# A change to a kernel

A Trainium2 kernel in Tile. Each change is traced through the code before it is run; then its result is given, and at the end why.

## The inputs

From the reference program:

~~~python
D_MODEL = 1024
BATCH = 1
SEQ = 256
DEPTH = 1
MEM_LEN = 256
GDN_HEADS = 4
GDN_DK = 128
GDN_DV = 128
GDN_CONV = 4
GDN_CHUNK = 64
SB_HEADS = 8
SB_DH = 64
SB_QBLOCK = 128
MEM_HEADS = 4
MEM_DH = 128
N_BRANCHES = 3
N_EXPERTS = 32
TOP_K = 4
D_FF = D_MODEL
SWIGLU_LIMIT = 7.0
SWIGLU_ALPHA = 1.702
MOE_BLOCK = 128
LN_EPS = 1e-5
NORM_EPS = 1e-6
DEEPNORM_ALPHA = (2 * DEPTH) ** 0.25
DEEPNORM_BETA = (8 * DEPTH) ** -0.25
GDN_QK = GDN_HEADS * GDN_DK
GDN_V = GDN_HEADS * GDN_DV
SB_W = SB_HEADS * SB_DH
MEM_W = MEM_HEADS * MEM_DH
GDN_CONV_CH = 2 * GDN_QK + GDN_V
IN_SIZES = (GDN_QK, GDN_QK, GDN_V, GDN_V, GDN_HEADS, GDN_HEADS, SB_W, SB_W, SB_W, MEM_W, N_BRANCHES * D_MODEL)
D_IN = sum(IN_SIZES)
kernel_name = 'hybrid_gdn_stickbreak_memxattn_moe_deepnorm'
_drawn_inputs = setup_inputs
def setup_inputs(seed: int = 0) -> dict:
    key = jax.random.key(seed)
    ks = jax.random.split(key, 24)
    f32 = jnp.float32
    nrm = lambda k, shape, scale: jax.random.normal(k, shape, f32) * scale
    dt = jnp.exp(jax.random.uniform(ks[5], (DEPTH, GDN_HEADS), f32, np.log(1e-3), np.log(1e-1)))
    return {
        'x': nrm(ks[0], (BATCH, SEQ, D_MODEL), 1.0),
        'mem': nrm(ks[1], (BATCH, MEM_LEN, D_MODEL), 1.0),
        'w_in': nrm(ks[2], (DEPTH, D_MODEL, D_IN), D_MODEL ** -0.5),
        'w_conv': nrm(ks[3], (DEPTH, GDN_CONV, GDN_CONV_CH), GDN_CONV ** -0.5),
        'a_log': jnp.log(jax.random.uniform(ks[4], (DEPTH, GDN_HEADS), f32, 1.0, 16.0)),
        'dt_bias': dt + jnp.log(-jnp.expm1(-dt)),
        'gdn_norm_w': 1.0 + nrm(ks[6], (DEPTH, GDN_DV), 0.01),
        'w_mem_kv': nrm(ks[7], (DEPTH, D_MODEL, 2 * MEM_W), D_MODEL ** -0.5),
        'w_p_gdn': nrm(ks[8], (DEPTH, GDN_V, D_MODEL), GDN_V ** -0.5),
        'w_p_sb': nrm(ks[9], (DEPTH, SB_W, D_MODEL), SB_W ** -0.5),
        'w_p_mem': nrm(ks[10], (DEPTH, MEM_W, D_MODEL), MEM_W ** -0.5),
        'w_o': nrm(ks[11], (DEPTH, D_MODEL, D_MODEL), D_MODEL ** -0.5 * DEEPNORM_BETA),
        'ln1_g': 1.0 + nrm(ks[12], (DEPTH, D_MODEL), 0.01),
        'ln1_b': nrm(ks[13], (DEPTH, D_MODEL), 0.01),
        'w_router': nrm(ks[14], (DEPTH, D_MODEL, N_EXPERTS), D_MODEL ** -0.5),
        'b_router': nrm(ks[15], (DEPTH, N_EXPERTS), 0.01),
        'w_gate_up': nrm(ks[16], (DEPTH, N_EXPERTS, D_MODEL, 2 * D_FF), D_MODEL ** -0.5),
        'b_gate_up': nrm(ks[17], (DEPTH, N_EXPERTS, 2 * D_FF), 0.01),
        'w_down': nrm(ks[18], (DEPTH, N_EXPERTS, D_FF, D_MODEL), D_FF ** -0.5 * DEEPNORM_BETA),
        'b_down': nrm(ks[19], (DEPTH, N_EXPERTS, D_MODEL), 0.01),
        'ln2_g': 1.0 + nrm(ks[20], (DEPTH, D_MODEL), 0.01),
        'ln2_b': nrm(ks[21], (DEPTH, D_MODEL), 0.01),
    }
def setup_inputs(seed=0):
    import zlib
    import numpy as np
    out = dict(_drawn_inputs(seed))
    spreads = {}
    factors = {'gdn_norm_w': 31.833,
     'ln1_g': 9.48,
     'ln1_b': 17.524,
     'b_router': 37.821,
     'b_gate_up': 21.418,
     'b_down': 41.865,
     'ln2_g': 200.0,
     'ln2_b': 191.577,
     'mem': 3.528,
     'w_mem_kv': 3.499,
     'w_p_mem': 3.706}
    for name, (base, spread) in spreads.items():
        noise = np.random.default_rng([zlib.crc32(name.encode()), seed]).standard_normal(out[name].shape)
        drawn = base * np.exp(spread * noise) if base else spread * noise
        out[name] = jnp.asarray(drawn.astype(out[name].dtype))
    for name, factor in factors.items():
        out[name] = (out[name] * factor).astype(out[name].dtype)
    return out
~~~

## The kernel

This version passes the check below. Parts that the changes do not touch are left out, as marked.

~~~python
import math
from contextlib import ExitStack
import concourse.bass as bass
import concourse.tile as tile
from concourse import mybir
from concourse._compat import with_exitstack
F32 = mybir.dt.float32
F32R = mybir.dt.float32r
I32 = mybir.dt.int32
U32 = mybir.dt.uint32
AF = mybir.ActivationFunctionType
OP = mybir.AluOpType
AX = mybir.AxisListType
PSUM = bass.MemoryType.PSUM
P = 128
T = 256
D = 1024
KT = D // P
NE = 32
CAP = 64
NRAW, NHL, NA, NB, XB, IFAT, LPP, Y1, Y2, Y3, SG, MG = 3, 3, 4, 3, 1, 23, 1, 3, 3, 3, 4, 2
ALPHA = 2 ** 0.25
NEG = -1.0e30
def bcast_rows(ap, n=P):
    return bass.AP(tensor=ap.tensor, offset=ap.offset, ap=[[0, n]] + [list(a) for a in ap.ap])
@with_exitstack
def tile_layer(ctx, tc, x, xT, memT, w_in, w_convT, a_log, dt_bias, gdn_norm_w, w_mem_kv, w_p_gdn, w_p_sb,
# ... lines 28 to 31 left out
    def dump(name, t):
        if name in dbg:
            nc.gpsimd.dma_start(dbg[name], t)
    const = ctx.enter_context(tc.tile_pool(name="const", bufs=1))
    mo = ctx.enter_context(tc.tile_pool(name="moec", bufs=1))
    smal = ctx.enter_context(tc.tile_pool(name="smal", bufs=2))
    wraw = ctx.enter_context(tc.tile_pool(name="wraw", bufs=1))
    def ctile(shape, name, dt=F32, pool=const, tag=None, padded=None):
        return pool.tile(shape, dt, name=name, tag=tag or name, padded_shape=padded)
    V = {}
    phase = {"load": None, "ops": []}
    def order(later, earlier):
        tc.add_manual_dep(later.ins, earlier.ins.name,
                          mybir.DependencyInfo(mybir.DependencyClass.NoSync, mybir.DependencyReason.DATA),
                          reason="activation table phase")
    def table(name):
        ld = nc.scalar.preload_act_table_set(name)
        for o in phase["ops"]:
            order(ld, o)
        phase["load"], phase["ops"] = ld, [ld]
    def act(out, in_, func, **kw):
        o = nc.scalar.activation(out, in_, func, **kw)
        if phase["load"] is not None:
            order(o, phase["load"])
            phase["ops"].append(o)
        return o
    lp = ctx.enter_context(tc.tile_pool(name="lp", bufs=1))
    whl = ctx.enter_context(tc.tile_pool(name="whl", bufs=1))
    gdn = ctx.enter_context(ExitStack())
    sv_pool = gdn.enter_context(tc.tile_pool(name="solvep", bufs=1, side="right"))
    wk1 = gdn.enter_context(tc.tile_pool(name="attnw1", bufs=1, side="right"))
    attn = ctx.enter_context(ExitStack())
    sbz = attn.enter_context(tc.tile_pool(name="sbz", bufs=2))
    wk = attn.enter_context(tc.tile_pool(name="attnw", bufs=1))
    tmp = attn.enter_context(tc.tile_pool(name="attnt", bufs=3))
    sbp = attn.enter_context(tc.tile_pool(name="sbp", bufs=2))
    ac = attn.enter_context(tc.tile_pool(name="attnc", bufs=1))
    used = {}
    def turn(pool, tag, n, shape, name, dt=F32, **kw):
        i = used.get(tag, 0)
        used[tag] = i + 1
        return pool.tile(shape, dt, name=name, tag=f"{tag}{i % n}", **kw)
    class Piece:
        def __init__(self, src, name, by="c", load=True):
            _, self.k, self.c = src.shape
            self.name, self.by, self.parts = name, by, []
            raw = turn(wraw, "raw", NRAW, [P, 2048], name)
            self.raw = raw[:, :self.k * self.c].rearrange("p (k c) -> p k c", c=self.c)
            if load:
                nc.sync.dma_start(self.raw, src)
        def split(self):
            h = len(self.parts)
            n = 1 if self.by == "all" else 2
            k, c = (self.k, self.c // n) if self.by != "k" else (self.k // n, self.c)
            src = self.raw[:, :, c * h:c * h + c] if self.by != "k" else self.raw[:, k * h:k * h + k, :]
            hl = turn(whl, "hl", NHL, [P, 2, k, c], f"{self.name}s{h}", F32R, padded_shape=[P, 2, k, 1024 // k])
            nc.scalar.copy(hl[:, 0], src)
            V["split"] = nc.vector.tensor_tensor(hl[:, 1], src, hl[:, 0].bitcast(F32), OP.subtract)
            self.parts.append(hl)
        def cols(self, k, c0, c1):
            if self.by == "k":
                hl, k = self.parts[k * 2 // self.k], k % (self.k // 2)
            elif self.by == "c":
                h = c0 * 2 // self.c
                hl, c0, c1 = self.parts[h], c0 - h * self.c // 2, c1 - h * self.c // 2
            else:
                hl = self.parts[0]
            return hl[:, 0, k, c0:c1], hl[:, 1, k, c0:c1]
    def kview(w):
        return w.rearrange("(k p) c -> p k c", p=P)
    def split_to(src, hi, lo, name, nsplit, eng):
        raw = turn(wraw, "raw", NRAW, [P, 2048], name).rearrange("p (k c) -> p k c", c=T)
        st = KT // nsplit
        for q in range(nsplit):
            ks = slice(q * st, (q + 1) * st)
            eng.dma_start(raw[:, ks], src[:, ks])
            nc.scalar.copy(hi[:, ks], raw[:, ks])
            nc.vector.tensor_tensor(lo[:, ks], raw[:, ks], hi[:, ks].bitcast(F32), OP.subtract)
    def split_ps(ps, hi, lo):
        nc.scalar.copy(hi, ps)
        nc.vector.tensor_tensor(lo, ps, hi.bitcast(F32), OP.subtract)
    xh = ctile([P, KT, T], "xh", F32R, pool=lp)
    xl = ctile([P, KT, T], "xl", F32R, pool=lp)
    X = (xh, xl)
# ... lines 116 to 133 left out
    def select(m, pats):
        nc.gpsimd.memset(m, 1.0)
        for pat, base, cm, op in pats:
            v = m.rearrange("p (a b) -> p a b", b=pat[1][1]) if len(pat) == 2 else m
            nc.gpsimd.affine_select(out=v, in_=v, pattern=pat, compare_op=op, fill=0.0, base=base,
                                    channel_multiplier=cm)
    def sel_mask(name, pats, pool):
        m = ctile([P, P], name, pool=pool)
        select(m, pats)
        return m
# ... lines 144 to 161 left out
    full = tmp.tile([P, P], F32, name="fulllo", tag="t2", padded_shape=[P, 2 * T])
# ... lines 163 to 167 left out
    def block_mask(name, size):
        lo = [[-size, P // size], [0, size]]
        hi = [[size, P // size], [0, size]]
        return sel_mask(name, [(lo, 0, 1, OP.is_ge), (hi, size - 1, -1, OP.is_ge)], ac)
# ... lines 172 to 177 left out
    def chunks(name, full):
        m = ctile([P, 64], name, pool=ac)
        nc.gpsimd.tensor_tensor(m, full[:, 0:64], full[:, 64:P], OP.add)
        return m
# ... lines 182 to 187 left out
    def ccol(val, name, pool=ac):
        t = ctile([P, 1], name, pool=pool)
        nc.gpsimd.memset(t, val)
        return t
# ... lines 192 to 195 left out
    psm = pmms.enter_context(tc.tile_pool(name="psm", bufs=3, space=PSUM))
    pss = pmms.enter_context(tc.tile_pool(name="pss", bufs=3, space=PSUM))
    def pmm(name):
        return psm.tile([P, 512], F32, name=name, tag="mm")
    def psl(name):
        return pss.tile([P, 512], F32, name=name, tag="sm")
    def tmp2(name):
        return tmp.tile([P, 2, T], F32, name=name, tag="t2")
    def acc3(out, lh, rh, n):
        i = 0
        for k in range(n):
            (ah, al), (bh, bl) = lh(k), rh(k)
            for a, b in ((ah, bh), (al, bh), (ah, bl)):
                nc.tensor.matmul(out, a, b, start=(i == 0), stop=(i == 3 * n - 1))
                i += 1
            if k % 4 == 3:
                yield
    def proj_T(xs, evac, name, n=KT, nm=2):
        def run(w):
            for g in range(nm // 2):
                ps = pmm(f"ps_{name}{g}")
                for j in range(2):
                    m = 2 * g + j
                    yield from acc3(ps[:, j * T:(j + 1) * T], lambda k: w.cols(k, m * P, m * P + P),
                                    lambda k: (xs[0][:, k, :], xs[1][:, k, :]), n)
                evac(g, ps)
        return run
    def proj_tok(xs, name, pc):
        def run(w):
            if pc == 0:
                V[name] = ctile([P, 2, 512], name, pool=wk, tag={"mv": "B"}.get(name))
            ps = pmm(f"ps_{name}{pc}")
            for i in range(2):
                tsl = slice(i * P, (i + 1) * P)
                yield from acc3(ps[:, i * T:(i + 1) * T], lambda k: (xs[0][:, k, tsl], xs[1][:, k, tsl]),
                                lambda k: w.cols(k, 0, 256), KT)
            nc.scalar.copy(V[name][:, :, 256 * pc:256 * pc + 256], ps.rearrange("p (i c) -> p i c", i=2))
        return run
    def evac_to(dst, pc):
        def f(g, ps):
            nc.scalar.copy(dst[:, 2 * pc:2 * pc + 2, :].rearrange("p a b -> p (a b)"), ps)
        return f
    def z_evac(pc):
        def f(g, ps):
            if pc == 0:
                V["z"] = ctile([P, 4, T], "z", pool=wk, tag="sv")
            evac_to(V["z"], pc)(g, ps)
        return f
# ... lines 244 to 261 left out
    KQ = ctile([P, 2, 4, 2, P], "KQ", pool=lp, tag="mix")
# ... lines 263 to 266 left out
    ysb = ctile([P, 2, 4, T], "ysb", F32R, pool=lp)
# ... lines 268 to 270 left out
    def ab_piece(w):
        ps = psl("ps_ab")
        yield from acc3(ps[:, :T], lambda k: w.cols(k, 0, P), lambda k: (xh[:, k, :], xl[:, k, :]), KT)
        V["gabT"] = tmp.tile([P, T], F32, name="gabT", tag="t2", padded_shape=[P, 2 * T])
        nc.vector.tensor_copy(V["gabT"][0:8, :], ps[0:8, :T])
    def ab_post():
        yield
        ps = psl("ps_abt")
        for i in range(2):
            nc.tensor.transpose(ps[:, i * 8:(i + 1) * 8], V["gabT"][0:8, i * P:(i + 1) * P], ident[0:8, 0:8])
        ab3 = ps[:, :16].rearrange("p (i c) -> p i c", i=2)
        act(beta, ab3[:, :, 4:8], AF.Sigmoid)
        nc.vector.tensor_tensor(ga, ab3[:, :, 0:4], dtb[:, None, :].to_broadcast([P, 2, 4]), OP.add)
        yield
    CH = (slice(0, 64), slice(64, 128))
    def bc8(m):
        return m[:, None, :].to_broadcast([P, 8, 64])
    def gdn_chain():
# ... lines 289 to 292 left out
        act(spa, spa, AF.Ln, bias=one_c)
# ... lines 294 to 319 left out
        dbT = tmp.tile([P, 8, 64], F32, name="dbT", tag="t2")
        B = ctile([P, 2, 4, P], "B", pool=wk)
# ... lines 322 to 334 left out
        ps = psl("ps_bb")
# ... lines 336 to 343 left out
        for src, kq, nm in ((ck, 0, "k"), (cq, 1, "q")):
# ... lines 345 to 394 left out
        def mm4(name, lhs, rhs):
            ps = psl(name)
            p3 = ps.rearrange("p (h t) -> p h t", h=4)
            for h in range(4):
                nc.tensor.matmul(p3[:, h, :], lhs[:, h, :], rhs[:, h, :], start=True, stop=True)
            return p3
        def bc4(m):
            return m[:, None, :].to_broadcast([P, 4, P])
        YB = ctile([P, 2, 4, P], "YB", pool=wk1, tag="ck")
        A_ = ctile([P, 2, 4, P], "A", pool=wk1, tag="cq")
        def solve_steps(i):
            def t4(tag):
                return sv_pool.tile([P, 4, P], F32, name=f"{tag}{i}", tag=tag)
            def turned(dst, src, name):
                ps = psl(name)
                p3 = ps.rearrange("p (h t) -> p h t", h=4)
                for h in range(4):
                    nc.tensor.transpose(p3[:, h, :], src[:, h, :], ident)
                nc.scalar.copy(dst, p3)
                return dst
            A = turned(A_[:, i], B[:, i], f"ps_A{i}")
            NB, NA = t4("nB"), t4("nA")
            nc.vector.tensor_tensor(NB, B[:, i], bc4(m8), OP.mult)
            nc.vector.tensor_tensor(NA, A, bc4(m8), OP.mult)
            Y = t4("y0")
# ... lines 420 to 429 left out
            Y = Yn
# ... lines 431 to 433 left out
            Y = Yn
            yield
            for size, tg in ((16, "y1"), (32, "y0"), (64, "")):
                YA = turned(t4("nB"), Y, f"ps_T{size}{i}")
                UA = t4("n2B")
                nc.gpsimd.tensor_tensor(UA, A, bc4(ring[size]), OP.mult)
                G = t4("n2A")
# ... lines 441 to 444 left out
                Y = Yn
# ... lines 446 to 455 left out
        S = None
        for n in range(4):
# ... lines 458 to 462 left out
            else:
# ... lines 464 to 467 left out
                vn = sbp.tile([P, 4, P], F32, name=f"vn{n}", tag="rec", bufs=3)
# ... lines 469 to 477 left out
            if n < 3:
# ... lines 479 to 482 left out
                S2 = sbp.tile([P, 4, P], F32, name=f"S{n}", tag="rec", bufs=3)
# ... lines 484 to 489 left out
                S = S2
# ... lines 491 to 504 left out
    def sb_pair(hp):
        isc = 64 ** -0.5
        z = sbz.tile([P, 2, 384], F32, name=f"z{hp}", tag="z")
# ... lines 508 to 513 left out
        e = sbz.tile([P, 2, 384], F32, name=f"e{hp}", tag="e", bufs=1)
        nc.vector.scalar_tensor_tensor(e, z, -1.0, z, op0=OP.mult, op1=OP.min)
        act(e, e, AF.Exp)
        act(e, e, AF.Ln, bias=one_c)
# ... lines 518 to 522 left out
        spl = sbz.tile([P, 2, 2, 384], F32R, name=f"spl{hp}", tag="spl", bufs=1)
# ... lines 524 to 527 left out
        for _ in range(Y1):
# ... lines 529 to 546 left out
        for _ in range(Y2):
            yield
        py = psl(f"ps_y{hp}")
# ... lines 550 to 556 left out
    def staggered(gens, depth, gap):
        gens, live, wait = list(gens), [], 0
        while gens or live:
            if gens and len(live) < depth and wait <= 0:
                live.append(gens.pop(0))
                wait = gap
# ... lines 563 to 569 left out
    def sb_chain():
        yield from staggered([sb_pair(hp) for hp in range(4)], 2, SG)
        V["sb"] = True
    msc = 128 ** -0.5
    def mem_head(h):
        ps = psl(f"ps_ms{h}")
# ... lines 576 to 578 left out
        mx = sbp.tile([P, 2], F32, name=f"mx{h}", tag="mx")
        nc.vector.tensor_reduce(mx, p3, AX.X, OP.max)
        nc.vector.tensor_scalar(mx, mx, -msc, None, op0=OP.mult)
        sm = sbp.tile([P, 2], F32, name=f"sm{h}", tag="sm")
        pe = sbz.tile([P, 2, T], F32, name=f"pe{h}", tag="z", padded_shape=[P, 2, 384])
# ... lines 584 to 589 left out
        for _ in range(Y3):
# ... lines 591 to 596 left out
        pT = sbz.tile([P, 2, T], F32, name=f"pT{h}", tag="spl", bufs=1, padded_shape=[P, 2, 768])
# ... lines 598 to 601 left out
        py = psl(f"ps_my{h}")
# ... lines 603 to 608 left out
    def mem_chain():
        yield from staggered([mem_head(h) for h in range(4)], 2, MG)
# ... lines 611 to 626 left out
    def gate_tile(key):
        n = 4 * key[0] + 2 * key[1] + key[2]
        if n in (6, 7):
            if n == 6:
                V["gx"] = V["ew"].tile([P, 2, 2, T], F32, name="gate6", tag="xg", bufs=XB)
            return V["gx"][:, n - 6]
        tag, bufs = {4: ("el", 2), 5: ("el", 2), 10: ("el", 2), 11: ("el", 2)}.get(n, ("e3", 3))
        return V["ew"].tile([P, 2, T], F32, name=f"gate{n}", tag=tag, bufs=bufs)
    def gate_evac(key):
        def evac(g, ps):
            gts[key] = gate_tile(key)
            act(gts[key].rearrange("p a b -> p (a b)"), ps, AF.Sigmoid)
        return evac
# ... lines 640 to 655 left out
        def run(w):
            yield from proj_T(V[f"y{b}"], evac, f"p{b}{hb}", n=4, nm=4)(w)
        return run
    l1T = ctile([P, 2, KT], "l1T", pool=mo)
    gW = ctile([P, KT, NE], "gW", pool=mo)
    c1 = ctile([P, NE], "c1", pool=mo)
    c0 = ctile([P, NE], "c0", pool=mo)
    def router_consts():
        ew = V["ew"]
        wr = ew.tile([P, KT, NE], F32, name="wr", tag="g2")
        bW = ew.tile([P, KT, NE], F32, name="bW", tag="g2")
        gbs = ew.tile([P, 2, NE], F32, name="gbs", tag="o_pr", bufs=1)
        brt = ew.tile([P, NE], F32, name="brt", tag="o_oh", bufs=1)
# ... lines 669 to 671 left out
        for _ in range(8):
            yield
        bias, braw = V["bias"], V["braw"]
        nc.scalar.copy(bias, braw)
        nc.vector.tensor_tensor(bias[64:P], braw[64:P], bias[64:P].bitcast(F32), OP.subtract)
        for _ in range(4):
# ... lines 678 to 682 left out
        for _ in range(4):
# ... lines 684 to 698 left out
    G = ctile([P, 2, NE], "G", pool=mo)
    sel = ctile([P, 2, NE], "sel", pool=mo)
    rank = ctile([P, 2, NE], "rank", pool=mo)
    slots = {}
    cnt = [0]
    def wpool_tile(name):
        pool, tag = slots["ring"][cnt[0] % len(slots["ring"])]
        cnt[0] += 1
        return pool.tile([P, 2048], F32, name=name, tag=tag)
    def etile(src, name, n=1):
        t = wpool_tile(name)
        v = t.rearrange("p (a b) -> p a b", b=src.shape[2])
        for a in range(n):
            w = src.shape[1] // n
            nc.sync.dma_start(v[:, a * w:(a + 1) * w], src[:, a * w:(a + 1) * w])
        return t
    def up_piece(e, k, reg=None):
        gu = w_gate_up[e:e + 1] if reg is None else w_gate_up[bass.ds(reg, 1)]
        return etile(gu[:, k * P:(k + 1) * P, :].rearrange("a p c -> p a c"), f"wu{e}_{k}")
    def down_piece(e, k, reg=None):
        dn = w_down[e:e + 1] if reg is None else w_down[bass.ds(reg, 1)]
        return etile(dn[:, k * 2 * P:(k + 1) * 2 * P, :].rearrange("o (a p) c -> p (o a) c", p=P), f"wd{e}_{k}",
                     2 if (e, k) == (nexp - 1, 3) else 1)
    WU, WD = {}, {}
# ... lines 723 to 728 left out
    def load_next():
        dst, fn, e, k = plan.pop(0)
        dst.setdefault(e, []).append(fn(e, k))
    def end_gdn():
        gdn.close()
        V["x1p"] = ctx.enter_context(tc.tile_pool(name="x1p", bufs=1, side="right"))
        wA = ctx.enter_context(tc.tile_pool(name="wA", bufs=1, side="right", reuse_waits="tile"))
        V["x1"] = ctile([P, 2, D], "x1", pool=V["x1p"])
        nc.gpsimd.dma_start(V["x1"], x.rearrange("(i p) d -> p i d", p=P))
        slots["ring"] = [(wA, f"w{i}") for i in range(NA)]
    chains = []
    def start(chain):
        def f():
            chains.append(chain())
        return f
    def drain():
        while chains:
            step()
    def step():
        for c in list(chains):
            try:
                next(c)
            except StopIteration:
                chains.remove(c)
    pieces = []
    def piece(src, name, run, before=None, after=None, **kw):
        pieces.append((src, name, run, before, after, kw))
    def in_cols(c0, n=256):
        return kview(w_in)[:, :, c0:c0 + n]
    for b, (nm, cs) in enumerate((("q", cq), ("k", ck), ("v", cv))):
# ... lines 759 to 761 left out
    def gdn_and_end():
        yield from ab_post()
        table("natural_log_exp_and_others")
        yield from gdn_chain()
        end_gdn()
    piece(in_cols(2048, P), "wab", ab_piece, by="all", after=start(gdn_and_end))
    for nm, cc, dst in (("sq", 2056, sqT), ("sk", 2568, skT)):
# ... lines 769 to 781 left out
    def begin_gates():
# ... lines 783 to 786 left out
        V["mo2"] = mo2 = ctx.enter_context(tc.tile_pool(name="mo2", bufs=1, reuse_waits="tile"))
        V["ew"] = ctx.enter_context(tc.tile_pool(name="ew", bufs=2, reuse_waits="tile"))
        wB = ctx.enter_context(tc.tile_pool(name="wB", bufs=1, reuse_waits="tile"))
# ... lines 790 to 801 left out
        V["bias"] = ctile([P, 3, 512], "bias", F32R, pool=mo2)
        V["brs"] = brs = ctile([P, NE, 2], "brs", pool=mo2)
# ... lines 804 to 806 left out
    def free(*tags):
        slots["ring"] += [(lp, t) for t in tags]
    for pc in range(2):
        piece(in_cols(1536 + 256 * pc), f"wz{pc}", proj_T(X, z_evac(pc), f"z{pc}"), after=begin_gates if pc else None)
    def gate_pieces(b, hb):
        for pc in range(2):
            piece(in_cols(4104 + 1024 * b + 512 * hb + 256 * pc), f"wg{b}{hb}{pc}",
                  proj_T(X, gate_evac((b, hb, pc)), f"g{b}{hb}{pc}"))
    def branch_piece(b, hb, **kw):
        piece(kview((w_p_gdn, w_p_sb, w_p_mem)[b])[:, :, 512 * hb:512 * hb + 512], f"wp{b}{hb}", wp_run(b, hb), **kw)
# ... lines 817 to 827 left out
    branch_piece(2, 1, after=lambda: open_tail())
# ... lines 829 to 833 left out
        src, name, run, before, after, kw = pieces[i]
# ... lines 835 to 845 left out
    def ln_finish(bs, i, name):
        mv = smal.tile([P, 2], F32, name=f"mv{name}{i}", tag="mv")
        nc.vector.bn_aggr(mv, bs)
        rs = smal.tile([P, 3], F32, name=f"rs{name}{i}", tag="rsl")
        nc.vector.tensor_scalar(rs[:, 0:1], mv[:, 1:2], 1e-5, None, op0=OP.add)
        V["pow"] = nc.gpsimd.tensor_tensor(rs[:, 1:2], rs[:, 0:1], mhalf, OP.pow)
        nm = rs[:, 2:3]
        nc.vector.tensor_scalar(nm, mv[:, 0:1], -1.0, None, op0=OP.mult)
        return nm, rs[:, 1:2]
    def open_tail():
        dump("mixT", V["mixT"])
        table("natural_log_exp_and_others")
        V["rT"] = [V["ew"].tile([P, 2, T], F32, name=f"rT{pc}", tag=("e3", "e3", "e3", "el")[pc],
                                bufs=(3, 3, 3, 2)[pc]) for pc in range(4)]
        free("sq", "mix")
    def some_expert_loads(n):
        for _ in range(n):
            if plan and cnt[0] < len(slots["ring"]):
                load_next()
    trans, rmm = [], []
    psr = {}
    def out_transpose(i, pc):
        x1 = V["x1"]
        tsl = slice(i * P, (i + 1) * P)
        pt = psl(f"ps_xt{i}{pc}")
        p3 = pt[:, :T].rearrange("p (k t) -> p k t", k=2)
        for k in range(2):
            nc.tensor.transpose(p3[:, k, :], x1[:, i, (2 * pc + k) * P:(2 * pc + k + 1) * P], ident)
        nc.scalar.copy(V["rT"][pc][:, :, tsl], p3)
        rmm.append((i, pc))
    def logits_mm(i, pc):
        if pc == 0:
            psr[i] = psm.tile([P, 512], F32, name=f"ps_r{i}", tag=f"r{i}", bufs=1)
        for k in (2 * pc, 2 * pc + 1):
            nc.tensor.matmul(psr[i][:, :NE], V["rT"][pc][:, k % 2, i * P:(i + 1) * P], gW[:, k, :], start=(k == 0),
                             stop=(k == KT - 1))
    def out_piece(pc):
        def run(w):
            x1 = V["x1"]
            for i in range(2):
# ... lines 886 to 888 left out
                for _ in acc3(ps, lambda k: (V["mx"][0][:, k, tsl], V["mx"][1][:, k, tsl]), lambda k: w.cols(k, 0, T), KT):
                    yield
                    if half == 0:
                        while rmm:
                            logits_mm(*rmm.pop(0))
                        while trans:
                            out_transpose(*trans.pop(0))
                    half += 1
                v = x1[:, i, T * pc:T * (pc + 1)]
                nc.vector.scalar_tensor_tensor(v, v, ALPHA, ps, op0=OP.mult, op1=OP.add)
                nc.vector.bn_stats(bst[:, i, pc, :], v)
                trans.append((i, pc))
        return run
    for pc in range(4):
        piece(kview(w_o)[:, :, 256 * pc:256 * pc + 256], f"wo{pc}", out_piece(pc), by="k")
    nmr = [None] * 2
    def router():
        while trans:
            while rmm:
                logits_mm(*rmm.pop(0))
            out_transpose(*trans.pop(0))
        nmr[0] = ln_finish(bst[:, 0], 0, "a")
        nmr[1] = ln_finish(bst[:, 1], 1, "a")
        while rmm:
            logits_mm(*rmm.pop(0))
        for i in range(2):
            l = lg[:, i, :]
# ... lines 916 to 919 left out
            oh4 = smal.tile([P, 4, NE], F32, name=f"oh{i}", tag="oh")
            nc.vector.tensor_tensor(oh4, ioe[:, None, :].to_broadcast([P, 4, NE]),
                                    ix8[:, i, 0:4, None].to_broadcast([P, 4, NE]), OP.is_equal)
            nc.vector.tensor_reduce(sel[:, i, :], oh4.rearrange("p k e -> p e k"), AX.X, OP.add)
    def gates_of():
        for i in range(2):
            nm = smal.tile([P, 1], F32, name=f"nm{i}", tag="nm")
            nc.gpsimd.tensor_scalar(nm, mx8[:, i, 0:1], -1.0, None, op0=OP.mult)
            ex = smal.tile([P, NE], F32, name=f"ex{i}", tag="ex")
            act(ex, lg[:, i, :], AF.Exp, bias=nm)
            sm = smal.tile([P, 1], F32, name=f"gs{i}", tag="gs")
            nc.vector.scalar_tensor_tensor(G[:, i, :], ex, 1.0, sel[:, i, :], op0=OP.mult, op1=OP.mult, accum_out=sm)
            nc.vector.reciprocal(sm, sm)
            nc.vector.tensor_scalar(G[:, i, :], G[:, i, :], sm, None, op0=OP.mult)
    def x1_norm():
        x1 = V["x1"]
        for i in range(2):
            nm, rs = nmr[i]
            nb = smal.tile([P, 1], F32, name=f"nb{i}", tag="nb")
            nc.gpsimd.tensor_tensor(nb, nm, rs, OP.mult)
            for h in range(2):
                v = x1[:, i, 512 * h:512 * h + 512]
                nc.scalar.activation(v, v, AF.Identity, scale=rs, bias=nb)
    cur = fetch(0)
    for i, (src, name, run, before, after, kw) in enumerate(pieces):
        nxt = fetch(i + 1)
        for n, _ in enumerate(run(cur)):
            if nxt is not None and n == 1 and nxt.by != "all":
                nxt.split()
            step()
        if after:
            after()
        cur = nxt
    x1, bias, brs, lnr, mo2, ew = [V[n] for n in ("x1", "bias", "brs", "lnr", "mo2", "ew")]
    router()
    ps = psl("ps_rk")
    nc.tensor.matmul(ps[:, 0:NE], stri, sel[:, 0, :], start=True, stop=True)
    nc.tensor.matmul(ps[:, NE:2 * NE], stri, sel[:, 1, :], start=True, stop=False)
    nc.tensor.matmul(ps[:, NE:2 * NE], ones, sel[:, 0, :], start=False, stop=True)
    p3 = ps[:, :2 * NE].rearrange("p (i e) -> p i e", i=2)
    nc.vector.scalar_tensor_tensor(rank, p3, 1.0, sel, op0=OP.add, op1=OP.mult)
    x1_norm()
    pmms.close()
    table("sigmoid_and_others")
    phase["load"] = None
    psy = ctx.enter_context(tc.tile_pool(name="psy", bufs=1, space=PSUM, reuse_waits="tile"))
    psg = ctx.enter_context(tc.tile_pool(name="psg", bufs=1, space=PSUM, reuse_waits="tile"))
    slots["ring"] += [(wraw, f"raw{i}") for i in range(NRAW)] + [(whl, f"hl{i}") for i in range(NHL)] + [(lp, "mq"), (lp, "ysb")]
    yps = [[psy.tile([P, 512], F32, name=f"y{i}{dh}", tag=f"y{i}{dh}") for dh in range(2)] for i in range(2)]
    XG, ACT, SEL, TU, YO = {}, {}, {}, {}, {}
    def load(e):
        while plan and plan[0][2] <= e - (plan[0][0] is WD):
            load_next()
    def gather(e, rcol):
        g2 = ew.tile([P, 2, 2, 64], F32, name=f"g2_{e}", tag="g2")
        nc.vector.tensor_tensor(g2, iot[:, None, None, :64].to_broadcast([P, 2, 2, 64]),
                                rcol[:, :, :, None].to_broadcast([P, 2, 2, 64]), OP.is_equal)
        xg = ew.tile([P, KT, 2, 64], F32, name=f"xg_{e}", tag="xg", bufs=XB)
        XG[e] = xg[:, :, 0, :]
        if e != "o":
            XG[e + 1] = xg[:, :, 1, :]
        for q in range(2):
            ps = psg.tile([P, 4, P], F32, name=f"ps_xg{e}{q}", tag=("misc", "o")[q])
            for k in range(4):
                d = 4 * q + k
                for i in range(2):
                    nc.tensor.matmul(ps[:, k, :], x1[:, i, d * P:(d + 1) * P], g2[:, i].rearrange("p a b -> p (a b)"),
                                     start=(i == 0), stop=(i == 1))
            for k in range(4):
                d = 4 * q + k
                dst = xg[:, d].rearrange("p a b -> p (a b)")
                g, b = l1T[:, 0, d:d + 1], l1T[:, 1, d:d + 1]
                if k % 2 == 0:
                    nc.scalar.activation(dst, ps[:, k, :], AF.Identity, scale=g, bias=b)
                else:
                    nc.vector.tensor_scalar(dst, ps[:, k, :], g, b, op0=OP.mult, op1=OP.add)
    def gemm1(e, sel, between=()):
        pg = psg.tile([P, 512], F32, name=f"pg{e}", tag="glu")
        pl = psg.tile([P, 512], F32, name=f"pl{e}", tag="lin")
        for t, ps in enumerate((pg, pl)):
            nc.tensor.matmul(ps, sel, bias[:, t, :], start=True, stop=False)
        outs = [(pg, 0), (pg, 1), (pl, 0), (pl, 1)]
        for k in range(KT):
            for c, (ps, h) in enumerate(outs):
                nc.tensor.matmul(ps[64 * h:64 * h + 64, :], XG[e][:, k, :], WU[e][k][:, 512 * c:512 * c + 512],
                                 start=False, stop=(k == KT - 1))
            if k < len(between):
                between[k]()
        g = ew.tile([P, 512], F32, name=f"eg{e}", tag="e3", bufs=3)
        s = ew.tile([P, 512], F32, name=f"es{e}", tag="e3", bufs=3)
        l = ew.tile([P, 512], F32, name=f"el{e}", tag="el")
        nc.vector.tensor_scalar(g, pg, 7.0, None, op0=OP.min)
        nc.vector.tensor_scalar(l, pl, 7.0, -7.0, op0=OP.min, op1=OP.max)
        act(s, g, AF.Sigmoid, scale=1.702)
        nc.vector.scalar_tensor_tensor(l, l, 1.0, g, op0=OP.add, op1=OP.mult)
        nc.vector.tensor_tensor(l, l, s, OP.mult)
        ACT[e] = l
    def turned(e, rc, gates):
        pt = psg.tile([P, 4, P], F32, name=f"pt{e}", tag="misc")
        for j in range(4):
            nc.tensor.transpose(pt[:, j, :], ACT[e][:, j * P:(j + 1) * P], ident)
        aT = ew.tile([P, 4, 2, 64], F32, name=f"aT{e}", tag="e3", bufs=3)
        nc.scalar.copy(aT.rearrange("p j a b -> p j (a b)"), pt)
        pq = psg.tile([P, 512], F32, name=f"pq{e}", tag="misc")
        gg = ctile([P, 2, P], f"gg{e}", pool=mo, tag="gW")
        nc.vector.tensor_tensor(gg, iot[:, None, :].to_broadcast([P, 2, P]), rc[:, :, None].to_broadcast([P, 2, P]),
                                OP.is_equal)
        for i in range(2):
            nc.tensor.transpose(pq[:, i * P:(i + 1) * P], gg[:, i, :], ident)
        for i in range(2):
            nc.tensor.matmul(pq[:, T:T + 1], gg[:, i, :], gates[i], start=(i == 0), stop=(i == 1), skip_group_check=True)
        gT = ew.tile([P, 2, P], F32R, name=f"gT{e}", tag="gT", bufs=1)
        nc.vector.tensor_copy(gT.rearrange("p i t -> p (i t)"), pq[:, :T])
        gs = ew.tile([P, 1], F32, name=f"gs{e}", tag="gs")
        nc.vector.tensor_copy(gs, pq[:, T:T + 1])
        TU[e] = aT, gT, gs
    def gemm2(e, sel):
        aT, gT, gs = TU.pop(e)
        po = psg.tile([P, 512], F32, name=f"po{e}", tag="o")
        nc.tensor.matmul(po, sel, bias[:, 2, :], start=True, stop=False)
        for ft in range(8):
            for h in range(2):
                nc.tensor.matmul(po[64 * h:64 * h + 64, :], aT[:, ft % 4, ft // 4, :],
                                 WD[e][ft // 2].rearrange("p (a c) -> p a c", a=2)[:, ft % 2, 512 * h:512 * h + 512],
                                 start=False, stop=(ft == 7))
        oh = ew.tile([P, 512], F32R, name=f"oh{e}", tag="e3", bufs=3)
        ol = ew.tile([P, 512], F32R, name=f"ol{e}", tag="e3", bufs=3)
        nc.scalar.activation(oh, po, AF.Copy, scale=gs)
        nc.vector.scalar_tensor_tensor(ol, po, gs, oh.bitcast(F32), op0=OP.mult, op1=OP.subtract)
        YO[e] = (gT, oh, ol)
    def scatter(e):
        gT, oh, ol = YO.pop(e)
        for n, o in enumerate((oh, ol)):
            for i in range(2):
                for h in range(2):
                    nc.tensor.matmul(yps[i][h], gT[64 * h:64 * h + 64, i, :], o[64 * h:64 * h + 64, :],
                                     start=(e == 0 and n == 0), stop=(e == nexp - 1 and n == 1), skip_group_check=True)
    RES = {}
    def residual(h):
        hs = slice(512 * h, 512 * h + 512)
        ps = ln_row(0, h, f"ps_ln{h}")
        RES[h] = [ew.tile([P, 512], F32, name=f"res{i}{h}", tag="e3", bufs=3) for i in range(2)]
        for i in range(2):
            nc.vector.scalar_tensor_tensor(RES[h][i], x1[:, i, hs], ALPHA, ps, op0=OP.mult, op1=OP.mult)
    def add_residual(h):
        for i in range(2):
            for q in range(4):
                r = 4 * h + q
                nc.tensor.matmul(yps[i][h][:, q * P:(q + 1) * P], V["al"][:, r:r + 1].to_broadcast([32, P]), lnr,
                                 start=False, stop=False, skip_group_check=True)
        for i in range(2):
            nc.tensor.matmul(yps[i][h], ident, RES[h][i], start=False, stop=False, skip_group_check=True)
    def ln_row(n, h, name):
        ps = psg.tile([P, 512], F32, name=name, tag="misc")
        for q in range(4):
            r = 8 * n + 4 * h + q
            nc.tensor.matmul(ps[:, q * P:(q + 1) * P], ident[0:32, r:r + 1].to_broadcast([32, P]), lnr, start=True,
                             stop=True, skip_group_check=True)
        return ps
    def ln2_rows():
        ln2 = wpool_tile("ln2").rearrange("p (n d) -> p n d", n=2)
        for h in range(2):
            for n in range(2):
                nc.scalar.copy(ln2[:, n, 512 * h:512 * h + 512], ln_row(2 + n, h, f"ps_l2{h}{n}"))
        return ln2
    def spread(halves, name, pool=smal, tag="oh", **kw):
        sel = pool.tile([P, P], F32R, name=name, tag=tag, **kw)
        nc.gpsimd.tensor_copy(sel.rearrange("p (c s) -> p c s", c=2), halves[:, :, None].to_broadcast([P, 2, 64]))
        return sel
    def largest_count():
        rmx = smal.tile([P, 1], F32, name="rmx", tag="rmx")
        nc.vector.tensor_reduce(rmx, rank.rearrange("p i e -> p (i e)"), AX.X, OP.max)
        ps = psg.tile([P, 512], F32, name="ps_mx", tag="misc")
        nc.tensor.transpose(ps[:1, :P], rmx, ident)
        rm1 = smal.tile([1, 1], F32, name="rm1", tag="rm1")
        nc.vector.tensor_reduce(rm1, ps[:1, :P], AX.X, OP.max)
        rmi = smal.tile([1, 1], I32, name="rmi", tag="rmi", bufs=1)
        nc.vector.tensor_copy(rmi, rm1)
        return rmi
    def further_slots():
        ring, c0 = slots["ring"], cnt[0]
        slots["ring"], cnt[0] = [ring[(c0 + j) % len(ring)] for j in range(8)], 0
        ecur = ctile([P, 1], "ecur", pool=mo2)
        nc.vector.memset(ecur, 0.0)
        rk = ctile([P, 2, NE], "rk", pool=mo2)
        nc.vector.tensor_scalar(rk, rank, -float(cap), None, op0=OP.add)
        i4 = ew.tile([P, 4, NE], F32, name="o_i4", tag="o_i4", bufs=1)
        nc.vector.tensor_tensor(i4, ident.rearrange("p (c e) -> p c e", e=NE), ioe[:, None, :].to_broadcast([P, 4, NE]),
                                OP.mult)
        row = ctile([P, 1], "orow", pool=mo2)
        nc.vector.tensor_reduce(row, i4, AX.XY, OP.add)
        half = ctile([P, 2], "ohalf", pool=mo2)
        nc.vector.tensor_reduce(half, brs.rearrange("p e c -> p c e"), AX.X, OP.add)
        with tc.For_i(0, -(-T // cap) - 1, 1):
            with tc.For_i(0, nexp, 1) as er:
                oh = ew.tile([P, NE], F32, name="o_oh", tag="o_oh", bufs=1)
                nc.vector.tensor_scalar(oh, ioe, ecur, None, op0=OP.is_equal)
                here = ew.tile([P, 1], F32, name="o_he", tag="o_he", bufs=1)
                nc.vector.tensor_tensor(here, row, ecur, OP.is_equal)
                rc = ew.tile([P, 2], F32, name="o_rc", tag="o_rc", bufs=1)
                gc = ew.tile([P, 2], F32, name="o_gc", tag="o_gc", bufs=1)
                for src, dst in ((rk, rc), (G, gc)):
                    pr = ew.tile([P, 2, NE], F32, name="o_pr", tag="o_pr", bufs=1)
                    nc.vector.tensor_tensor(pr, src, oh[:, None, :].to_broadcast([P, 2, NE]), OP.mult)
                    nc.vector.tensor_reduce(dst, pr, AX.X, OP.add)
                zo = ew.tile([P, 2], F32, name="o_zo", tag="o_zo", bufs=1)
                nc.vector.tensor_scalar(zo, half, here, None, op0=OP.mult)
                osel = spread(zo, "osel", ew, "o_i4", bufs=1)
                WU["o"] = [up_piece("o", k, er) for k in range(KT)]
                gather("o", rc[:, :, None].to_broadcast([P, 2, 2]))
                gemm1("o", osel)
                WD["o"] = [down_piece("o", k, er) for k in range(4)]
                turned("o", rc, [gc[:, i:i + 1] for i in range(2)])
                gemm2("o", osel)
                scatter("o")
                nc.vector.tensor_scalar(ecur, ecur, 1.0, None, op0=OP.add)
            nc.vector.memset(ecur, 0.0)
            nc.vector.tensor_scalar(rk, rk, -float(cap), None, op0=OP.add)
        slots["ring"], cnt[0] = ring, c0
    for e in range(nexp + 1):
        load(e)
        if e == IFAT:
            load(e + 1)
        if e < nexp:
            if e % 2 == 0:
                gather(e, rank[:, :, e:e + 2])
            SEL[e] = spread(brs[:, e, :], f"sel{e}")
            if e in (5, 7):
                residual((e - 5) // 2)
            between = [lambda: scatter(e - 2)] if e - 2 in YO else []
            if e:
                between.append(lambda: turned(e - 1, rank[:, :, e - 1], [G[:, i, e - 1:e] for i in range(2)]))
            gemm1(e, SEL[e], between)
            if e in (5, 7):
                add_residual((e - 5) // 2)
        else:
            scatter(e - 2)
            turned(e - 1, rank[:, :, e - 1], [G[:, i, e - 1:e] for i in range(2)])
        if e == 0:
            gates_of()
        if e == nexp - 1:
            ln2 = ln2_rows()
        if e:
            gemm2(e - 1, SEL[e - 1])
        if e == 2:
            rmi = largest_count()
        if e == IFAT:
            scatter(e - 1)
            with tc.If(nc.values_load(rmi[0:1, 0:1], min_val=0, max_val=T) > cap):
                further_slots()
    scatter(nexp - 1)
    fin = []
    for i in range(2):
        bs = smal.tile([P, 2, 6], F32, name=f"bsb{i}", tag="bs")
        for h in range(2):
            nc.vector.bn_stats(bs[:, h, :], yps[i][h])
        nm, rs = ln_finish(bs, i, "b")
        nb = smal.tile([P, 1], F32, name=f"nbo{i}", tag="nb")
        V["nb"] = nc.vector.tensor_tensor(nb, nm, rs, OP.mult)
        fin.append((nm, rs, nb))
    for i in range(2):
        nm, rs, nb = fin[i]
        for h in range(2):
            hs = slice(512 * h, 512 * h + 512)
            v = x1[:, i, hs]
            if i == h:
                nc.scalar.activation(v, yps[i][h], AF.Identity, scale=rs, bias=nb)
                eng = nc.gpsimd if i == 0 else nc.vector
                order(eng.tensor_tensor(v, v, ln2[:, 0, hs], OP.mult), V["pow"] if i == 0 else V["nb"])
                eng.tensor_tensor(v, v, ln2[:, 1, hs], OP.add)
            else:
                order(nc.vector.scalar_tensor_tensor(v, yps[i][h], nm, ln2[:, 0, hs], op0=OP.add, op1=OP.mult), V["nb"])
                nc.vector.scalar_tensor_tensor(v, v, rs, ln2[:, 1, hs], op0=OP.mult, op1=OP.add)
            nc.sync.dma_start(out[i * P:(i + 1) * P, hs], v)
NAMES = ("x", "xT", "memT", "w_in", "w_convT", "a_log", "dt_bias", "gdn_norm_w", "w_mem_kv", "w_p_gdn", "w_p_sb",
         "w_p_mem", "w_o", "ln1_g", "ln1_b", "ln1_T", "w_router", "b_router", "w_gate_up", "b_gate_up", "w_down",
         "b_down", "ln2_g", "ln2_b")
def layout(inputs):
    import numpy as np
    a = {k: np.ascontiguousarray(np.asarray(v)[0]) for k, v in inputs.items()}
    a["xT"] = np.ascontiguousarray(a["x"].T)
    a["memT"] = np.ascontiguousarray(a["mem"].T)
    a["w_convT"] = np.ascontiguousarray(a["w_conv"].T.reshape(12, P, 4).transpose(1, 0, 2))
    a["ln1_T"] = np.ascontiguousarray(np.stack([a["ln1_g"], a["ln1_b"]]).reshape(2, KT, P).transpose(2, 0, 1))
    return {n: a[n] for n in NAMES}
def kernel(**inputs):
    import concourse.bacc as bacc
    from concourse.bass_utils import run_bass_kernel_spmd
    nc = bacc.Bacc("TRN2", target_bir_lowering=False, num_devices=1)
    arrays, args = {}, []
    for name, a in layout(inputs).items():
        arrays[f"in_{name}_dram"] = a
        args.append(nc.dram_tensor(f"in_{name}_dram", a.shape, mybir.dt.from_np(a.dtype), kind="ExternalInput").ap())
    args.append(nc.dram_tensor("out_0_dram", (T, D), F32, kind="ExternalOutput").ap())
    with tile.TileContext(nc) as tc:
        tile_layer(tc, *args)
    r = run_bass_kernel_spmd(nc, [arrays], core_ids=[0])
    return r.results[0]["out_0_dram"].reshape(1, T, D)
~~~

## The check

Each version is built for the chip and then run in the instruction-level simulator with its race detector on. The run must end, and the outputs must be finite and agree with the reference within bounds. A version can fail by a data race, a semaphore race, a deadlock, NaN or inf, wrong values, a read of memory that it has not written, or a refusal by the build. The simulator fills memory that was never written with NaN and refuses most reads of bytes that still belong to an earlier tile. Tile gives a tile its slot at its first write; tiles of one tag take their slots in the order in which the code first writes them, while other ready work may be reordered; a deadlock over slots is found when the kernel is built. The race detector takes semaphore waits and drains, with what follows from them, as order. Queue order serves between TensorE's matmuls and transposes, except in the row-tile case below; on another engine it does not order a compute instruction's write after an earlier compute instruction's read, whatever the distance. It also counts as data races, when nothing orders them, two engines on one PSUM bank and 32-partition quadrant, reads included; two matmuls from different row tiles of one tiling mode into one bank and quadrant; and two Pool instructions in which different Q7 cores both read or both write the same 16 partitions, the cores being counted from each operand's start partition. A wait on an engine's compute instruction covers its earlier compute instructions. Most reads of SBUF or PSUM bytes last written under another tensor's name are refused, padding included.

## Change 1, to the kernel above

~~~diff
--- before.py
+++ after.py
@@ -966,7 +966,7 @@
     psg = ctx.enter_context(tc.tile_pool(name="psg", bufs=1, space=PSUM, reuse_waits="tile"))
     slots["ring"] += [(wraw, f"raw{i}") for i in range(NRAW)] + [(whl, f"hl{i}") for i in range(NHL)] + [(lp, "mq"), (lp, "ysb")]
     yps = [[psy.tile([P, 512], F32, name=f"y{i}{dh}", tag=f"y{i}{dh}") for dh in range(2)] for i in range(2)]
-    XG, ACT, SEL, TU, YO = {}, {}, {}, {}, {}
+    XG, ACT, SEL, TU, YO, UP, PO = {}, {}, {}, {}, {}, {}, {}
     def load(e):
         while plan and plan[0][2] <= e - (plan[0][0] is WD):
             load_next()
@@ -979,7 +979,7 @@
         if e != "o":
             XG[e + 1] = xg[:, :, 1, :]
         for q in range(2):
-            ps = psg.tile([P, 4, P], F32, name=f"ps_xg{e}{q}", tag=("misc", "o")[q])
+            ps = psg.tile([P, 4, P], F32, name=f"ps_xg{e}{q}", tag="misc")
             for k in range(4):
                 d = 4 * q + k
                 for i in range(2):
@@ -993,18 +993,19 @@
                     nc.scalar.activation(dst, ps[:, k, :], AF.Identity, scale=g, bias=b)
                 else:
                     nc.vector.tensor_scalar(dst, ps[:, k, :], g, b, op0=OP.mult, op1=OP.add)
-    def gemm1(e, sel, between=()):
-        pg = psg.tile([P, 512], F32, name=f"pg{e}", tag="glu")
-        pl = psg.tile([P, 512], F32, name=f"pl{e}", tag="lin")
-        for t, ps in enumerate((pg, pl)):
+            yield
+    def up_bias(e, sel):
+        UP[e] = [psg.tile([P, 512], F32, name=f"p{nm}{e}", tag=tag) for nm, tag in (("g", "glu"), ("l", "lin"))]
+        for t, ps in enumerate(UP[e]):
             nc.tensor.matmul(ps, sel, bias[:, t, :], start=True, stop=False)
+    def gemm1(e):
+        pg, pl = UP.pop(e)
         outs = [(pg, 0), (pg, 1), (pl, 0), (pl, 1)]
         for k in range(KT):
             for c, (ps, h) in enumerate(outs):
                 nc.tensor.matmul(ps[64 * h:64 * h + 64, :], XG[e][:, k, :], WU[e][k][:, 512 * c:512 * c + 512],
                                  start=False, stop=(k == KT - 1))
-            if k < len(between):
-                between[k]()
+            yield k
         g = ew.tile([P, 512], F32, name=f"eg{e}", tag="e3", bufs=3)
         s = ew.tile([P, 512], F32, name=f"es{e}", tag="e3", bufs=3)
         l = ew.tile([P, 512], F32, name=f"el{e}", tag="el")
@@ -1014,12 +1015,16 @@
         nc.vector.scalar_tensor_tensor(l, l, 1.0, g, op0=OP.add, op1=OP.mult)
         nc.vector.tensor_tensor(l, l, s, OP.mult)
         ACT[e] = l
-    def turned(e, rc, gates):
+    def turned(e, sel, rc, gates, between=None):
         pt = psg.tile([P, 4, P], F32, name=f"pt{e}", tag="misc")
         for j in range(4):
             nc.tensor.transpose(pt[:, j, :], ACT[e][:, j * P:(j + 1) * P], ident)
+        if between:
+            between()
         aT = ew.tile([P, 4, 2, 64], F32, name=f"aT{e}", tag="e3", bufs=3)
         nc.scalar.copy(aT.rearrange("p j a b -> p j (a b)"), pt)
+        PO[e] = po = psg.tile([P, 512], F32, name=f"po{e}", tag="o")
+        nc.tensor.matmul(po, sel, bias[:, 2, :], start=True, stop=False)
         pq = psg.tile([P, 512], F32, name=f"pq{e}", tag="misc")
         gg = ctile([P, 2, P], f"gg{e}", pool=mo, tag="gW")
         nc.vector.tensor_tensor(gg, iot[:, None, :].to_broadcast([P, 2, P]), rc[:, :, None].to_broadcast([P, 2, P]),
@@ -1033,15 +1038,16 @@
         gs = ew.tile([P, 1], F32, name=f"gs{e}", tag="gs")
         nc.vector.tensor_copy(gs, pq[:, T:T + 1])
         TU[e] = aT, gT, gs
-    def gemm2(e, sel):
+    def gemm2(e):
         aT, gT, gs = TU.pop(e)
-        po = psg.tile([P, 512], F32, name=f"po{e}", tag="o")
-        nc.tensor.matmul(po, sel, bias[:, 2, :], start=True, stop=False)
+        po = PO.pop(e)
         for ft in range(8):
             for h in range(2):
                 nc.tensor.matmul(po[64 * h:64 * h + 64, :], aT[:, ft % 4, ft // 4, :],
                                  WD[e][ft // 2].rearrange("p (a c) -> p a c", a=2)[:, ft % 2, 512 * h:512 * h + 512],
                                  start=False, stop=(ft == 7))
+            if ft % 2:
+                yield ft // 2
         oh = ew.tile([P, 512], F32R, name=f"oh{e}", tag="e3", bufs=3)
         ol = ew.tile([P, 512], F32R, name=f"ol{e}", tag="e3", bufs=3)
         nc.scalar.activation(oh, po, AF.Copy, scale=gs)
@@ -1081,7 +1087,7 @@
         for h in range(2):
             for n in range(2):
                 nc.scalar.copy(ln2[:, n, 512 * h:512 * h + 512], ln_row(2 + n, h, f"ps_l2{h}{n}"))
-        return ln2
+                yield ln2
     def spread(halves, name, pool=smal, tag="oh", **kw):
         sel = pool.tile([P, P], F32R, name=name, tag=tag, **kw)
         nc.gpsimd.tensor_copy(sel.rearrange("p (c s) -> p c s", c=2), halves[:, :, None].to_broadcast([P, 2, 64]))
@@ -1126,48 +1132,69 @@
                 nc.vector.tensor_scalar(zo, half, here, None, op0=OP.mult)
                 osel = spread(zo, "osel", ew, "o_i4", bufs=1)
                 WU["o"] = [up_piece("o", k, er) for k in range(KT)]
-                gather("o", rc[:, :, None].to_broadcast([P, 2, 2]))
-                gemm1("o", osel)
+                up_bias("o", osel)
+                for _ in gather("o", rc[:, :, None].to_broadcast([P, 2, 2])):
+                    pass
+                for _ in gemm1("o"):
+                    pass
                 WD["o"] = [down_piece("o", k, er) for k in range(4)]
-                turned("o", rc, [gc[:, i:i + 1] for i in range(2)])
-                gemm2("o", osel)
+                turned("o", osel, rc, [gc[:, i:i + 1] for i in range(2)])
+                for _ in gemm2("o"):
+                    pass
                 scatter("o")
                 nc.vector.tensor_scalar(ecur, ecur, 1.0, None, op0=OP.add)
             nc.vector.memset(ecur, 0.0)
             nc.vector.tensor_scalar(rk, rk, -float(cap), None, op0=OP.add)
         slots["ring"], cnt[0] = ring, c0
-    for e in range(nexp + 1):
-        load(e)
-        if e == IFAT:
-            load(e + 1)
-        if e < nexp:
-            if e % 2 == 0:
-                gather(e, rank[:, :, e:e + 2])
-            SEL[e] = spread(brs[:, e, :], f"sel{e}")
-            if e in (5, 7):
-                residual((e - 5) // 2)
-            between = [lambda: scatter(e - 2)] if e - 2 in YO else []
-            if e:
-                between.append(lambda: turned(e - 1, rank[:, :, e - 1], [G[:, i, e - 1:e] for i in range(2)]))
-            gemm1(e, SEL[e], between)
-            if e in (5, 7):
-                add_residual((e - 5) // 2)
-        else:
-            scatter(e - 2)
-            turned(e - 1, rank[:, :, e - 1], [G[:, i, e - 1:e] for i in range(2)])
-        if e == 0:
-            gates_of()
-        if e == nexp - 1:
-            ln2 = ln2_rows()
-        if e:
-            gemm2(e - 1, SEL[e - 1])
-        if e == 2:
-            rmi = largest_count()
-        if e == IFAT:
-            scatter(e - 1)
-            with tc.If(nc.values_load(rmi[0:1, 0:1], min_val=0, max_val=T) > cap):
-                further_slots()
-    scatter(nexp - 1)
+    def pair(e):
+        return gather(e, rank[:, :, e:e + 2])
+    def turn_down(e):
+        turned(e, SEL[e], rank[:, :, e], [G[:, i, e:e + 1] for i in range(2)], (lambda: scatter(e - 1)) if e - 1 in YO else None)
+    with tc.manual_schedule(engines={mybir.EngineType.PE}):
+        SEL[0] = spread(brs[:, 0, :], "sel0")
+        up_bias(0, SEL[0])
+        for _ in pair(0):
+            pass
+        rows2 = ln2 = None
+        for e in range(nexp + 1):
+            load(e)
+            if e == IFAT:
+                load(e + 1)
+            nxt = None
+            if e < nexp:
+                if e in (5, 7):
+                    residual((e - 5) // 2)
+                for k in gemm1(e):
+                    if k == 1 and e:
+                        turn_down(e - 1)
+                    if e == nexp - 1 and 2 <= k < 6:
+                        rows2 = rows2 or ln2_rows()
+                        ln2 = next(rows2)
+                if e in (5, 7):
+                    add_residual((e - 5) // 2)
+                if e % 2 and e + 1 < nexp and e != IFAT:
+                    nxt = pair(e + 1)
+                    next(nxt)
+            else:
+                turn_down(e - 1)
+            if e + 1 < nexp:
+                SEL[e + 1] = spread(brs[:, e + 1, :], f"sel{e + 1}")
+            if e == 0:
+                gates_of()
+                rmi = largest_count()
+            else:
+                for k in gemm2(e - 1):
+                    if nxt and k == 1:
+                        next(nxt)
+            if e == IFAT:
+                scatter(e - 1)
+                with tc.If(nc.values_load(rmi[0:1, 0:1], min_val=0, max_val=T) > cap):
+                    further_slots()
+                for _ in pair(e + 1):
+                    pass
+            if e + 1 < nexp:
+                up_bias(e + 1, SEL[e + 1])
+        scatter(nexp - 1)
     fin = []
     for i in range(2):
         bs = smal.tile([P, 2, 6], F32, name=f"bsb{i}", tag="bs")
~~~

### Trace

1. The diff, hunk by hunk.
 - Dicts `UP`, `PO` are added.
 - `gather`: both PSUM halves use tag `misc` (the second half was `o`), and it becomes a generator that yields after each half.
 - `up_bias` is new: it allocates `glu` and `lin` and writes their bias matmul. `gemm1` pops them and yields k.
 - `turned`: the `pt` transposes come first, then an optional `between()`, then `aT`, the `po` bias matmul (tag `o`), `pq` (`misc`), `gT`.
 - `gemm2`: pops `PO`, yields after each odd ft.
 - `ln2_rows`: yields after each of four copies.
 - `further_slots`: same work through the new calls.
 - Main loop: everything sits under `tc.manual_schedule(engines={mybir.EngineType.PE})`. `scatter(e - 1)` moves inside `turned(e)`, after its transposes. `rmi` moves to e = 0. Gathers move behind `gemm1` of odd e. `up_bias(e + 1)` ends each trip.

2. PSUM banks. `psy` has four tags and `psg` has four (`misc`, `o`, `glu`, `lin`), all with `bufs=1`. A bank is 2 KiB per partition and there are eight, so all eight are taken. Every `misc` tile therefore waits until the previous `misc` tile has been fully read.

3. First trip, e = 0. `up_bias(0, SEL[0])` writes `glu` and `lin`. `pair(0)` runs q = 0 and q = 1 in `misc`, the second after the first's four evacuations. `gemm1(0)` follows; k = 1 does nothing because e is 0. `largest_count` transposes into `misc`, reading `rank`, which was written before the loop. `up_bias(1)` waits for the DVE reads of `pg0`, `pl0`. Nothing here waits on a later PE instruction.

4. `SEL` tiles, tag `oh` in `smal`, two slots. `sel{e+1}` is written in trip e after `turn_down(e - 1)`, the last reader of `SEL[e - 1]`. Live are `SEL[e]` and `SEL[e + 1]`: two. This closes.

5. `gT`, one slot. `turned(e)` emits `scatter(e - 1)`, the last reader of `gT{e-1}`, before it writes `gT{e}`. At e = 23 the explicit `scatter(e - 1)` covers 22, so the `gT` of "o" is free to be written, and in trip 24 the test `e - 1 in YO` for 22 is false. Closed by `YO.pop(e)`.

6. `xg`, XB = 1. The gather for e + 1 is emitted after all matmuls of `gemm1(e)` for odd e, so the only older readers precede it on PE. At e = 23 it is held back until after the `If`, so "o" can use the slot between. Closed. In `gemm2`, k == 1 comes once (ft = 3), so the second half is emitted exactly once.

7. Tag `e3`, three slots, an ordinary trip. Order of first writes: `aT{e-1}`, `eg{e}`, `es{e}`, `oh{e-1}`, `ol{e-1}`, then `aT{e}`. `oh{e-1}` and `ol{e-1}` take slots of tiles already read. `aT{e}` takes the third. `eg{e+1}` and `es{e+1}` need `oh{e-1}`, `ol{e-1}` free; their readers in `scatter(e - 1)` are emitted in `turned(e)` before them. An ordinary trip closes.

8. Trip e = 5, with `residual(0)`. Does the changed place of `scatter` matter here? At the end of trip 4, `gemm2(3)` wrote `oh3`, `ol3` in `e3`; their only release is `scatter(3)`. `eg4`, `es4`, `aT3` can be released. So of the three slots two are held by `oh3`, `ol3` and one is free.
 `residual(0)` runs first in trip 5:
 `ps = ln_row(0, h, f"ps_ln{h}")` writes `misc`;
 `nc.vector.scalar_tensor_tensor(RES[h][i], x1[:, i, hs], ALPHA, ps, ...)` for i = 0, 1 reads it.
 `res00` takes the free slot. It stays live until `add_residual(0)` after `gemm1(5)`. `res10` then needs a slot of `oh3` or `ol3`, so it waits for `scatter(3)`.

9. Where `scatter(3)` stands on PE. In trip 5, `gemm1(5)` yields k = 0, then k = 1, when `turn_down(4)` calls `turned(4, ...)` with `between` = `scatter(3)` (3 is in `YO`). The lines are
 `pt = psg.tile([P, 4, P], F32, name=f"pt{e}", tag="misc")`, four `nc.tensor.transpose(pt[:, j, :], ...)`, and only then `between()`.
 `pt4` needs the `misc` slot. That slot belongs to `ps_ln0` until both DVE reads of it have run, the second being the write of `res10`.

10. The cycle: `res10` waits for an `e3` slot, hence for `scatter(3)`; `scatter(3)` stands behind the `pt4` transposes on PE; `pt4` waits for `misc`, hence for `res10`. Can PE step past? The loop puts PE under `manual_schedule`, which by its name and argument keeps PE in the written order, and the Trainium skill's page on TensorE says matmuls start and complete in program order, with only weight loads pulled ahead. Can `res10` find another slot? `es4` and `eg4` slots are already reused: three slots hold `oh3`, `ol3`, `res00`, and `aT4`, `eg5` come after `res10` in tag order. `res00` is freed only by `add_residual(0)`, after `gemm1(5)`, still later on PE. No way out.

11. The earlier form as a cross-check of the counting. There, `between` was `[scatter(e - 2), turned(e - 1)]`: `scatter(3)` ran at k = 0 and the transposes of `turned(4)` at k = 1, so `oh3`, `ol3` were freed before `misc` was asked for, and `res10` could run. The constant of three slots thus agrees with the passing code; the swap of those two, with PE under `manual_schedule`, is what closes the cycle. Trip 7 repeats it with `oh5`, `ol5`, `ps_ln1`.

12. Remaining places. `ln2_rows` at e = 31, k = 2 to 5: four `next` calls for four yields; each `ln_row` takes `misc` after `pq30` is copied out, and `gT30` has its slot since `scatter(29)` precedes. Parts of the ring are added in lines left out, so its length is not formed; the last twelve loads are at most `WU[31]` and `WD[30]`, and the printed tags already exceed that. `po` in tag `o`: `po{e}` is written in trip e + 1 after `gemm2(e - 1)` was emitted and evacuated by ScalarE and DVE; those writes of `oh`, `ol` have slots in ordinary trips. `up_bias` operands are the same as before. No other fault shows.

13. Weighing. The slot cycle at e = 5 depends on no timing: three `e3` slots, one `misc` bank and the PE order fix it. Over slots such a cycle is found when the kernel is built, before any value is produced. The only reservation is the exact strictness of `manual_schedule`, whose body is not printed: if `scatter(3)` could be taken ahead of `pt4`, the cycle would open. Forecast: a deadlock.

Verdict before the run: it deadlocks (chance of passing: 7 in 100).

### Result

The version deadlocked.

~~~text
DeadlockException: Deadlock detected!
Tile g2_10_5104 (needed by I-5105, InstTensorTensor from kernel.py::975) is waiting for a slot of tag 'g2' of pool 'ew' (bufs=2); all of that tag's slots are held by g2_6_4555, g2_8_4839.
Tile sel6_4571 (needed by I-4572, InstTensorCopy from kernel.py::1093) is waiting for a slot of tag 'oh' of pool 'smal' (bufs=2); all of that tag's slots are held by sel4_4287, sel5_4418.
Tile gg5_4660 (needed by I-4661, InstTensorTensor from kernel.py::1030) is waiting for a slot of tag 'gW' of pool 'moec' (bufs=1); all of that tag's slots are held by gg4_4503.
Tile res10_4474 (needed by I-4476, InstTensorScalarPtr from kernel.py::1069) is waiting for a slot of tag 'e3' of pool 'ew' (bufs=3); all of that tag's slots are held by oh3_4436, ol3_4437, res00_4473.
Tile pt4_4485 (needed by I-4486, InstMatmult from kernel.py::1021) is waiting for a slot of tag 'misc' of pool 'psg' (bufs=1); all of that tag's slots are held by ps_ln0_4468.
Tile wd5_3_4632 (needed by I-4633, InstDMACopy from kernel.py::713) is waiting for a slot of tag 'hl0' of pool 'whl' (bufs=1); all of that tag's slots are held by wu5_2_4448.
Tile wu7_0_4728 (needed by I-4729, InstDMACopy from kernel.py::713) is waiting for a slot of tag 'hl1' of pool 'whl' (bufs=1); all of that tag's slots are held by wu5_3_4450.
Tile wu7_1_4730 (needed by I-4731, InstDMACopy from kernel.py::713) is waiting for a slot of tag 'hl2' of pool 'whl' (bufs=1); all of that tag's slots are held by wu5_4_4452.
Tile wu7_2_4732 (needed by I-4733, InstDMACopy from kernel.py::713) is waiting for a slot of tag 'mq' of pool 'lp' (bufs=1); all of that tag's slots are held by wu5_5_4454.
Tile wu7_3_4734 (needed by I-4735, InstDMACopy from kernel.py::713) is waiting for a slot of tag 'ysb' of pool 'lp' (bufs=1); all of that tag's slots are held by wu5_6_4456.
[cut]
~~~

## Trying a fix

Step 10 found it: in the message, res10 waits for tag e3, held by oh3, ol3 and res00, while pt4 waits for misc, held by ps_ln0. The repair must put scatter(3) ahead of the residual; calling residual after turn_down keeps the new transpose order. Trip 7 is mended too.

~~~diff
--- before.py
+++ after.py
@@ -1163,9 +1163,9 @@
             nxt = None
             if e < nexp:
-                if e in (5, 7):
-                    residual((e - 5) // 2)
                 for k in gemm1(e):
                     if k == 1 and e:
                         turn_down(e - 1)
+                        if e in (5, 7):
+                            residual((e - 5) // 2)
                     if e == nexp - 1 and 2 <= k < 6:
                         rows2 = rows2 or ln2_rows()
~~~

pt4 now asks for misc before ps_ln0 does, and scatter(3) frees oh3 and ol3. Then aT4, res00 and res10 fill the three e3 slots; eg5 and es5 wait for add_residual(0), which needs neither. Misc passes from pq4 to ps_ln0 and then to the next gather. No buffer is added. The remaining risk is a later fault hidden by this one, chiefly around the If or the final trips, so a pass is likely but not certain. Chance of passing: 77 in 100.

The patched version passed the check.

The run confirms that the patch breaks the cycle and that the build finds no hidden one; the patched version was not run on a chip. It cures the fault for the check, trip 7 included, and gives up having `residual` written ahead of `gemm1` in those two trips. "The repair must put scatter(3) ahead of the residual" is too strong: calling `between()` before the `pt4` transposes would also open the cycle.

## Why change 1 failed

A wait for a slot cannot be met when the instruction that frees the slot stands, on an engine kept in written order, behind one that waits for the first waiter. This follows from the code's buffer counts and PE order, and the build's message bears it out. Before the change `scatter(e - 2)` ran at k = 0, before `turned(e - 1)` at k = 1, and PE was under no manual schedule.

On a chip. The build stops while the instructions are being ordered, so no program exists and nothing reaches a chip.

The trace in hindsight. Steps 8 to 10 decided it, and the message prints the holders that they named.

Step 10 rested on a guess about `manual_schedule`, "by its name and argument", since its body is not printed; the build's refusal agrees with it and answers the reservation in step 13. The build already stopped at the cycle of trip 5, so that trip 7 repeats it (step 11) was not seen on its own. Step 12 leaned on left-out `plan` and ring lines for the `ln2` slot; the patched version keeps those lines and passes the check.

To carry over. When a change moves the instructions that release slots behind another allocation on a manually scheduled engine, list the holders of each shared tag in ordinary and exceptional trips (here e = 5 and 7). Check that no instruction that must run before one slot is freed itself waits for a slot whose release stands, on that engine, behind a wait for the first.
